# A change to a kernel

A Trainium2 kernel in Tile for eight cores. Each change is traced through the code before it is run; then its result is given, and at the end why.

## The inputs

From the reference program:

~~~python
D_MODEL = 1024
BATCH = 1
SEQ = 512
DEPTH = 2
GRID_W = 64
CTX_LEN = 256
D_MIX = D_MODEL
N_GROUPS_MIX = 4
GROUP_W = D_MIX // N_GROUPS_MIX
D_FF = 4 * D_MODEL
NORM_EPS = 1e-6
GN_EPS = 1e-5
CONV_K = 31
CONV_NORM_GROUPS = 4
RW_HEAD = 64
RW_HEADS = GROUP_W // RW_HEAD
RW_DECAY_LORA = 64
RW_A_LORA = 64
RW_GATE_LORA = 128
RW_LNX_EPS = 64e-5
POOL_WINDOWS = (2, 4, 8, 16)
POOL_CH = GROUP_W // len(POOL_WINDOWS)
MLA_HEADS = 4
MLA_NOPE = 64
MLA_ROPE = 32
MLA_V = 64
MLA_Q_RANK = 256
MLA_KV_RANK = 128
ROPE_BASE = 10000.0
Q_BLOCK = 128
N_CONV_IN = 2 * GROUP_W
N_POOL_IN = GROUP_W
N_Q_IN = MLA_Q_RANK
N_RW_IN = 3 * GROUP_W + RW_GATE_LORA + 2 * RW_DECAY_LORA + 2 * RW_A_LORA
N_KV_IN = MLA_KV_RANK + MLA_ROPE
OFF_POOL = N_CONV_IN
OFF_Q = OFF_POOL + N_POOL_IN
OFF_RW = OFF_Q + N_Q_IN
OFF_KV = OFF_RW + N_RW_IN
P_IN = OFF_KV + N_KV_IN
RW_R = 0
RW_K = GROUP_W
RW_V = 2 * GROUP_W
RW_G = 3 * GROUP_W
RW_W = RW_G + RW_GATE_LORA
RW_A = RW_W + 2 * RW_DECAY_LORA
~~~

The reference program's inputs, by name, type and shape, before any split over the cores:

~~~text
x: bfloat16 [1, 512, 1024]
c: bfloat16 [1, 1024]
ctx: bfloat16 [1, 256, 1024]
c_ctx: bfloat16 [1024]
ada_w: bfloat16 [2, 1024, 6144]
ada_b: bfloat16 [2, 6144]
norm1_g: bfloat16 [2, 1024]
norm2_g: bfloat16 [2, 1024]
w_in: bfloat16 [2, 1024, 2336]
w_out: bfloat16 [2, 1024, 1024]
conv_dw: bfloat16 [2, 31, 256]
conv_db: bfloat16 [2, 256]
conv_gn_g: bfloat16 [2, 256]
conv_gn_b: bfloat16 [2, 256]
conv_pw: bfloat16 [2, 256, 256]
pool_w: bfloat16 [2, 4, 64, 64]
pool_scale: bfloat16 [2, 256]
rw_mu_prev: bfloat16 [2, 1152]
rw_mu_next: bfloat16 [2, 1152]
rw_w0: bfloat16 [2, 2, 256]
rw_w2: bfloat16 [2, 2, 64, 256]
rw_a0: bfloat16 [2, 2, 256]
rw_a2: bfloat16 [2, 2, 64, 256]
rw_g2: bfloat16 [2, 128, 256]
rw_kk: bfloat16 [2, 256]
rw_ka: bfloat16 [2, 256]
rw_rk: bfloat16 [2, 4, 64]
rw_lnx_g: bfloat16 [2, 256]
rw_lnx_b: bfloat16 [2, 256]
mla_qn_g: bfloat16 [2, 256]
mla_wuq: bfloat16 [2, 256, 384]
mla_kvn_g: bfloat16 [2, 128]
mla_wukv: bfloat16 [2, 128, 512]
mlp_w1: bfloat16 [2, 1024, 4096]
mlp_w2: bfloat16 [2, 4096, 1024]
final_g: bfloat16 [1024]
~~~

## The kernel

This version passes the check below. Parts that the changes do not touch are left out, as marked.

~~~python
import contextlib
import numpy as np
import ml_dtypes
import concourse.bass as bass
from concourse import mybir
F = mybir.ActivationFunctionType
A = mybir.AluOpType
AX = mybir.AxisListType
BF = mybir.dt.bfloat16
F32 = mybir.dt.float32
G8 = [list(range(8))]
ALL8 = ("core_a", "core_b", "hbm")
HD = ("core_a", "core_b")
CDEC = 0.5 * float(np.exp(-0.5))
def input_shard_spec():
    return {
        "x": (None, ALL8, None),
        "ctx": (None, ALL8, None),
        "ada_w": (None, None, ALL8),
        "ada_b": (None, ALL8),
        "mlp_w1": (None, None, ALL8),
        "mlp_w2": (None, ALL8, None),
# ... lines 23 to 54 left out
        inv = np.zeros((128, 2, 96))
# ... lines 56 to 62 left out
        hp = (c // 2) % 2
        cf[c, 64 * hp:64 * hp + 64, 258] = 1.0
    return cb.astype(ml_dtypes.bfloat16), cf
def bc(ap, axis, n):
    a = ap.unsqueeze(axis)
    shp = list(a.shape)
    shp[axis] = n
    return a.broadcast_to(shp)
def kernel(tc, ins, outs):
    nc = tc.nc
    V, S, P, T, DQ = nc.vector, nc.scalar, nc.gpsimd, nc.tensor, nc.sync
# ... lines 74 to 79 left out
    QS = [slice(0, 64), slice(64, 128)]
    MAN = {mybir.EngineType.PE, mybir.EngineType.DVE, mybir.EngineType.Activation, mybir.EngineType.Pool}
    MAN2 = {mybir.EngineType.PE, mybir.EngineType.DVE, mybir.EngineType.Activation}
    SYNC = mybir.DependencyInfo(mybir.DependencyClass.Sync, mybir.DependencyReason.DATA)
    hd64 = (pid // 2) * 64
    d64 = (pid % 2) * 64
    with tc.sbuf_pool(name="sb", bufs=1) as sb, tc.psum_pool(name="pA", bufs=4) as pA, \
            tc.psum_pool(name="pB", bufs=2) as pB, tc.psum_pool(name="pC", bufs=2) as pC:
        def st(name, shape, dt=BF, tag=None):
            return sb.tile(list(shape), dt, name=name, tag=tag or name)
        def pa(dt=F32):
            return pA.tile([128, 512 if dt == F32 else 1024], dt, tag="a", name="psa")
        def pb(dt=F32):
            return pB.tile([128, 512 if dt == F32 else 1024], dt, tag="b", name="psb")
        def pc(dt=F32):
            return pC.tile([128, 512 if dt == F32 else 1024], dt, tag="c", name="psc")
        def mm(out, lhsT, rhs, start=True, stop=True):
            return T.matmul(out, lhsT, rhs, start=start, stop=stop, skip_group_check=True)
        def tr(out, in_, ident):
            return T.transpose(out, in_, ident)
        def act(out, in_, f, **k):
            return S.activation(out, in_, f, **k)
        def tt(out, a, b, op, eng=None):
            return (eng or V).tensor_tensor(out=out, in0=a, in1=b, op=op)
        def ts(out, a, s1, s2, op0, op1=A.bypass, eng=None):
            return (eng or V).tensor_scalar(out, a, s1, s2, op0, op1)
        def stt(out, a, s, b, op0, op1):
            return V.scalar_tensor_tensor(out=out, in0=a, scalar=s, in1=b, op0=op0, op1=op1)
        def exchange(pairs):
            with tc.collective(replica_groups=G8, shared_outs=[o for o, _, _ in pairs], sems=1) as cc:
                (recv,) = cc.sems
                inc = 0
                for o, i, k in pairs:
                    inc += cc.remote_dma_broadcast_einops(o, i, remote_sem=recv, **k)
                cc.wait_inc(recv, inc, acquire=[o for o, _, _ in pairs])
        cin = st("cin", [16, 128])
        DQ.dma_start(out=cin[0:8, :], in_=ins["c"][0].rearrange("(k p) -> k p", p=128))
        S.dma_start(out=cin[8:16, :], in_=ins["c_ctx"][:].rearrange("(k p) -> k p", p=128))
        ident = st("ident", [128, 128])
        S.dma_start(out=ident[:], in_=id_d[:, :])
        r128 = lambda ap: ap.rearrange("l (k p) -> k l p", p=128)
        RA = st("prowA", [32, 2, 128])
# ... lines 122 to 125 left out
        S.dma_start(out=RA[16:22], in_=r128(ins["ada_b"]))
        S.dma_start(out=RA[0:8], in_=r128(ins["norm1_g"]))
        S.dma_start(out=RA[8:16], in_=r128(ins["norm2_g"]))
# ... lines 129 to 137 left out
        TRI = cb[:, 0:128]
# ... lines 139 to 142 left out
        I2 = cb[:, 448:512]
# ... lines 144 to 187 left out
        SEG = ((0, 0, 64), (1, 64, 96))
        def load_params():
            R = st("prow", [85, 2, 128])
# ... lines 191 to 201 left out
            SW = {}
# ... lines 203 to 228 left out
        def load_poolw():
            for g in range(4):
                o = 64 * (g % 2)
                DQ.dma_start(out=SW["poolw"][o:o + 64, :, g // 2, o:o + 64], in_=ins["pool_w"][:, g].rearrange("l p c -> p l c"))
        def conv_diags(l, eng):
            cvd = st("cvd", [128, 62, 64])
            for j in range(0, 62, 16):
                n = min(16, 62 - j)
                tt(cvd[:, j:j + n, :], bc(I2, 1, n), bc(pars[:, l, j:j + n], 2, 64), A.mult, eng=eng)
            return cvd
        def load_in(l, dep=None):
            W = {}
            wi = ins["w_in"][l].rearrange("(k p) c -> p k c", p=128)
            W["rwg"] = st("w_rwg", [128, 8, 1152])
            for k in range(0, 8, 2):
                later(dep, W["rwg"][:, k:k + 2, :], wi[:, k:k + 2, 1024:2176])
            W["qkv"] = st("w_qkv", [128, 8, 416])
            later(dep, W["qkv"][:, :, 0:256], wi[:, :, 768:1024])
            later(dep, W["qkv"][:, :, 256:416], wi[:, :, 2176:2336])
            for nm in ("w2d", "a2d", "w0", "poolw"):
                W[nm] = SW[nm][:, l]
            return W
        def load_cp(l, W):
            wi = ins["w_in"][l].rearrange("(k p) c -> p k c", p=128)
            W["cp"] = st("w_cp", [128, 8, 768], tag="big2")
            for k in range(0, 8, 4):
                DQ.dma_start(out=W["cp"][:, k:k + 4, :], in_=wi[:, k:k + 4, 0:768])
        def later(dep, out, in_):
            d = DQ.dma_start(out=out, in_=in_)
            if dep is not None:
                tc.add_manual_dep(d.ins, dep.ins.name, SYNC, reason="weights behind the exchange")
        def load_mix(l, W, dep):
            W["wukv"] = st("wukv", [128, 512])
            later(dep, W["wukv"][:], ins["mla_wukv"][l])
            W["wuq"] = st("wuq", [128, 2, 384])
            later(dep, W["wuq"][:], ins["mla_wuq"][l].rearrange("(k p) c -> p k c", p=128))
            W["g2"] = st("g2", [128, 256])
            later(dep, W["g2"][:], ins["rw_g2"][l])
            W["pw"] = st("pw", [128, 2, 256])
            later(dep, W["pw"][:], ins["conv_pw"][l].rearrange("(k p) c -> p k c", p=128))
        def load_out(l, W, dep):
            W["out"] = st("w_out", [128, 8, 1024])
            wo = ins["w_out"][l].rearrange("(k p) c -> p k c", p=128)
            for k in range(0, 8, 2):
                later(dep, W["out"][:, k:k + 2, :], wo[:, k:k + 2, :])
        def load_mlp(l, W, dep):
            W["w1"] = st("w1", [128, 8, 512])
            w1 = ins["mlp_w1"][l].rearrange("(k p) c -> p k c", p=128)
            W["w2"] = st("w2", [128, 4, 1024])
            w2 = ins["mlp_w2"][l].rearrange("(k p) c -> p k c", p=128)
            for k in range(2):
                later(dep, W["w1"][:, 4 * k:4 * k + 4, :], w1[:, 4 * k:4 * k + 4, :])
            for k in range(2):
                later(dep, W["w2"][:, 2 * k:2 * k + 2, :], w2[:, 2 * k:2 * k + 2, :])
        def ada(l):
# ... lines 284 to 301 left out
            return m6, gm
        def rms_rep(n, pool=pa):
            sq = st("sq", [128, 8, 96])
            act(sq[:, :, 0:n], x[:, :, 0:n], F.Square)
# ... lines 306 to 317 left out
        def norm_mod(dst, pieces, gmi, m6, jb, n, done, lo=None):
# ... lines 319 to 323 left out
            R = rms_rep(n)
# ... lines 325 to 337 left out
            return last
        def resid(po, m0, nm, a0, pc, m6, jg):
            tmp = st("rtmp", [128, 8, 64], F32, tag="hid")
            for s, a, b in pc:
                t = tmp[:, 0:nm, 0:b - a]
                xs = x[:, m0:m0 + nm, a:b]
                tt(t, po[:, :, a - a0:b - a0], bc(m6[:, jg, m0:m0 + nm, s], 2, b - a), A.mult)
                last = tt(xs, xs, t, A.add)
            return last
        def layer(l, W, m6, gm, hooks):
            NT = 96 if l == 0 else 64
            HT = NT // 2
# ... lines 350 to 352 left out
            NB = 3 if l == 0 else 2
# ... lines 354 to 360 left out
            def fm(ps, j, w):
                for k in range(8):
                    wk = w(k)
                    if len(wk.shape) == 2:
                        mm(ps[:, 96 * j:96 * j + 96], wk, h[:, k, :], start=(k == 0), stop=(k == 7))
                    else:
                        for a in range(2):
                            mm(ps[64 * a:64 * a + 64, 96 * j:96 * j + 96], wk[:, a], h[:, k, :], start=(k == 0), stop=(k == 7))
# ... lines 369 to 397 left out
            with (tc.issue_after(hooks["prev"].ins) if hooks["prev"] else contextlib.nullcontext()):
                dgs = []
                for g in range(3):
                    M = 128
# ... lines 402 to 421 left out
            def rope(dst, src, nh, n, tmpname, eng=V):
                t1 = st(tmpname + "a", [96, nh, 32], F32)
                t2 = st(tmpname + "b", [96, nh, 32], F32)
                tt(t1[0:n], src, bc(cosT[0:n], 1, nh), A.mult, eng=eng)
                for a in range(2):
                    for j in range(2):
                        o, q_ = 16 * a + 8 * j, 16 * a + 8 * (1 - j)
                        tt(t2[0:n, :, o:o + 8], src[:, :, q_:q_ + 8], bc(sinT[0:n, o:o + 8], 1, nh), A.mult, eng=eng)
                tt(dst, t1[0:n], t2[0:n], A.add, eng=eng)
            def stack(dst, src, lo_at, eng=V):
                hi = [j for j in range(3) if j != lo_at]
                for j in hi:
                    eng.tensor_copy(dst[:, :, j, :], src)
                tt(dst[:, :, lo_at, :], src, dst[:, :, hi[0], :], A.subtract, eng=eng)
            kv = {}
            def kv_thread():
# ... lines 438 to 448 left out
                QN = st("QN", [128, 3, 2, 96])
# ... lines 450 to 470 left out
            def own_thread():
                tcg = st("tcg", [128, 192], F32)
                act(tcg[:], p3_[:, 192:384], F.Tanh, scale=0.5)
                stt(own[:, 0:2, :].rearrange("p a t -> p (a t)"), tcg[:], 1.0, p3_[:, 0:192], A.add, A.mult)
                yield
                p4_ = pc()
                for a in range(2):
                    fm(p4_, a, lambda k: W["cp"][:, k, 512 + 128 * a:640 + 128 * a])
                fm(p4_, 2, lambda k: wr[:, k, 768:896])
                S.copy(own[:, 2:5, :].rearrange("p a t -> p (a t)"), p4_[:, 0:288])
                exchange([(Eall[:, 1:9], own[:], dict(repeat="R p f t -> S p R f t"))])
            def groupnorm(src_ps, eps, nm):
                s6 = st(nm + "s6", [96, 4, 6], F32)
                mv = st(nm + "mv", [96, 4, 2], F32)
                for g in range(4):
                    V.bn_stats(s6[0:NT, g, :], src_ps[:, 64 * g:64 * g + 64])
                    V.bn_aggr(mv[0:NT, g, :], s6[0:NT, g, :])
                ve = st(nm + "ve", [96, 4], F32)
                ts(ve[0:NT], mv[0:NT, :, 1], eps, None, A.add)
                rs = st(nm + "rs", [96, 4], F32)
                tt(rs[0:NT], ve[0:NT], mhalf[0:NT, 0:4], A.pow, eng=P)
                xh = st(nm + "xh", [96, 256])
                for g in range(4):
                    ts(xh[0:NT, 64 * g:64 * g + 64], src_ps[:, 64 * g:64 * g + 64], mv[0:NT, g, 0:1], rs[0:NT, g:g + 1], A.subtract, A.mult)
                return xh
# ... lines 496 to 500 left out
            def pool_thread():
                def nslot(s, a):
                    return Eall[:, bass.ds(pid + s, 1), :, a:a + 15].rearrange("p o f t -> p (o f) t")
# ... lines 504 to 529 left out
                    tt(win[:, a, 0:NB], win[:, a, 0:NB], iv, A.mult, eng=P)
                    tt(dl[:, a, 0:NB], win[:, a, 0:NB], up[:, a, 0:NB, 15:47], A.subtract, eng=P)
                yield
                pp = pc()
                for a in range(2):
                    mm(pp[:, 96 * a:96 * a + NT], W["poolw"][:, a, :], dl[:, a, 0:NB].rearrange("p b t -> p (b t)"))
                for a in range(2):
                    act(ypl[:, a, 0:NT], pp[:, 96 * a:96 * a + NT], F.Copy, scale=par[:, 68 + a:69 + a])
                yd["ypl"] = ypl
                yield
# ... lines 540 to 549 left out
                sgt = st("sgt", [128, 96])
                ts(sgt[:, 0:NT], tg[:, 0:NT], 0.5, 0.5, A.mult, A.add)
                yield
                pgt = pc()
                for a in range(2):
                    mm(pgt[:, 96 * a:96 * a + NT], W["g2"][:, 128 * a:128 * a + 128], sgt[:, 0:NT])
                gate = st("gate", [128, 2, 96])
                S.copy(gate[:, :, 0:NT], pgt[:, 0:192].rearrange("p (h t) -> p h t", t=96)[:, :, 0:NT])
                yd["gate"] = gate
            def conv_thread():
                cv = st("cv", [128, 2, 96])
                pcv = pc()
                for a in range(2):
                    for j in range(31):
                        for q in QS:
                            mm(pcv[q, 96 * a:96 * a + NT], hooks["cvd"][q, 2 * j + a, :], uc[q, a, 0:NB, j:j + 32], start=(j == 0), stop=(j == 30))
                        if j % 6 == 5:
                            yield
                    act(cv[:, a, 0:NT], pcv[:, 96 * a:96 * a + NT], F.Identity, scale=0.5, bias=par[:, 62 + a:63 + a])
                yield
                pt = pc(BF)
                for a in range(2):
                    tr(pt[0:NT, 128 * a:128 * a + 128], cv[:, a, 0:NT], ident[:])
                yield
                xh = groupnorm(pt[0:NT, 0:256], 1e-5, "cg_")
                yield
                pt2 = pc(BF)
                for a in range(2):
                    tr(pt2[:, 96 * a:96 * a + NT], xh[0:NT, 128 * a:128 * a + 128], ident[0:NT, 0:NT])
                gh = st("gh", [128, 4], F32)
                ts(gh[:], par[:, 64:68], 0.5, None, A.mult)
                yield
                zc = st("zc", [128, 2, 96], F32)
# ... lines 583 to 589 left out
                yield
                ycv = st("ycv", [128, 2, 96])
                for m in range(2):
                    pcv = pc()
                    for a in range(2):
                        mm(pcv[:, 0:NT], W["pw"][:, a, 128 * m:128 * m + 128], scv[:, a, 0:NT], start=(a == 0), stop=(a == 1))
                    S.copy(ycv[:, m, 0:NT], pcv[:, 0:NT])
                yd["ycv"] = ycv
            def att_thread():
                QN, ckv, ckt, krT = kv["t"]
# ... lines 600 to 608 left out
                def hilo(dst, ps, direct=False):
                    if direct:
                        S.copy(dst[0], ps)
                        tt(dst[1], ps, dst[0], A.subtract)
                        return
                    f = st("hlf", [128, 2, 96], F32, tag="tcg")
                    S.copy(f[:, :, 0:NT], ps)
                    S.copy(dst[0], f[:, :, 0:NT])
                    tt(dst[1], f[:, :, 0:NT], dst[0], A.subtract, eng=P)
# ... lines 618 to 655 left out
                for hh in range(4):
                    tr(pt[0:96, 96 * hh:96 * hh + NT], qst[0:NT, hh].rearrange("p a c -> p (a c)"), ident[0:NT, 0:NT])
                qrT = st("qrT", [96, 4, 96])
                V.tensor_copy(qrT[:, :, 0:NT], pt[0:96, 0:384].rearrange("p (h t) -> p h t", t=96)[:, :, 0:NT])
                PT = st("PT", [96, 8, 384], tag="hid")
                NP = 384 if l == 0 else 256
                def score(dst, n_, hh, t0, t1, r0, r1, k0, k1):
                    a, b = ((qab[:, 0, hh, t0:t1], ckv[:, r0:r1, 0, k0:k1]), (qab[:, 1, hh, t0:t1], ckv[:, r0:r1, 0, k0:k1]),
                            (qab[:, 0, hh, t0:t1], ckv[:, r0:r1, 1, k0:k1]), (qrT[:, hh, t0:t1], krT[:, r0:r1, k0:k1]))[n_]
                    return mm(dst, a, b, start=(n_ == 0), stop=(n_ == 3))
                def softmax(parts, name, pr):
                    mx = st("mx" + name, [128, 3], F32)
                    sm = st("sm" + name, [128, 3], F32)
                    for i, (ps, d) in enumerate(parts):
                        V.tensor_reduce(mx[:, i:i + 1], ps, AX.X, A.max)
                        yield
                    if len(parts) == 2:
                        tt(mx[:, 0:1], mx[:, 0:1], mx[:, 1:2], A.max)
                    ts(mx[:, 2:3], mx[:, 0:1], -sc, None, A.mult)
                    for i, (ps, d) in enumerate(parts):
                        act(d, ps.rearrange("p (r t) -> p r t", r=d.shape[1]), F.Exp, scale=sc, bias=mx[:, 2:3], accum_out=sm[:, i:i + 1])
                        yield
                    if len(parts) == 2:
                        tt(sm[:, 0:1], sm[:, 0:1], sm[:, 1:2], A.add)
                    V.reciprocal(sm[:, 2:3], sm[:, 0:1])
                    return sm[:, 2:3]
                def flip(pr, o):
                    pt = pb(BF)
                    for r in range(8):
                        tr(pt[0:96, 128 * r:128 * r + 128], pr[:, r, :], ident[:])
                    V.tensor_copy(PT[:, :, o:o + 128], pt[0:96, :].rearrange("p (r t) -> p r t", r=8))
                yield
                inv = {}
                for hp in range(2):
                    s1, s2 = pb(), pb()
                    for s_, r_ in ((s1, 0), (s2, 4)):
                        for n_ in range(4):
                            for e in range(2):
                                score(s_[64 * e:64 * e + 64, 0:384], n_, 2 * hp + e, 0, 64, r_, r_ + 4, 0, 96)
                            if n_ % 2:
                                yield
                    pr = sb.tile([128, 8, 96], BF, name="pr", tag="pr", bufs=2)
                    inv[hp] = yield from softmax([(s1[:, 0:384], pr[:, 0:4, :]), (s2[:, 0:384], pr[:, 4:8, :])], f"l{hp}", pr)
                    yield
                    flip(pr, 128 * hp)
                    yield
                if l == 0:
                    s1 = pb()
                    for hh in range(4):
                        pass
                    for n_ in range(4):
                        for hh in range(4):
                            score(s1[32 * hh:32 * hh + 32, 0:256], n_, hh, 64, 96, 0, 8, 64, 96)
                    yield
                    prc = sb.tile([128, 8, 96], BF, name="pr", tag="pr", bufs=2)
                    P.memset(prc[:], 0.0)
                    inv[2] = yield from softmax([(s1[:, 0:256], prc[:, :, 64:96])], "c", prc)
                    yield
                    flip(prc, 256)
                yield
                pol = pb()
                for r in range(8):
                    mm(pol[:, 0:NP], ckt[:, r, :], PT[:, r, 0:NP], start=(r == 0), stop=(r == 7))
                ol = st("ol", [128, 384])
                S.copy(ol[:, 0:NP], pol[:, 0:NP])
                yield
                yat = st("yat", [128, 2, 96])
                po = pb()
                for hp in range(2):
                    for e in range(2):
                        hh = 2 * hp + e
                        mm(po[64 * e:64 * e + 64, 64 * hp:64 * hp + 64], ol[:, 64 * hh:64 * hh + 64], wkv4[:, hh, 1, :])
                yield
                yt = st("yt", [128, 3, 64])
                for hp in range(2):
                    act(yt[:, hp, :], po[:, 64 * hp:64 * hp + 64], F.Copy, scale=inv[hp])
                if l == 0:
                    poc = pb()
                    for hh in range(4):
                        mm(poc[32 * hh:32 * hh + 32, 0:64], ol[:, 256 + 32 * hh:288 + 32 * hh], wkv4[:, hh, 1, :])
                    act(yt[:, 2, :], poc[:, 0:64], F.Copy, scale=inv[2])
                for hp in range(2):
                    pt = pb(BF)
                    for e in range(2):
                        q = slice(64 * e, 64 * e + 64)
                        tr(pt[q, 0:64], yt[q, hp, :], ident[q, q])
                    S.copy(yat[:, hp, 0:64], pt[:, 0:64])
                if l == 0:
                    pt = pb(BF)
                    tr(pt[0:64, 0:128], yt[:, 2, :], ident[:])
                    for hh in range(4):
                        S.copy(yat[64 * (hh % 2):64 * (hh % 2) + 64, hh // 2, 64:96], pt[0:64, 32 * hh:32 * hh + 32])
                yd["yat"] = yat
            def runs(r, g, o, n):
                if o + 128 * n <= 771:
                    return pb3[r, g, o:o + 128 * n].rearrange("q (i u) -> q i u", u=128)[:, :, 0:64]
                return pb3[r, g, o - 64:o - 64 + 128 * n].rearrange("q (i u) -> q i u", u=128)[:, :, 64:128]
            def shift2(g):
                z = [pa(), pa()]
                for i0, n, o in ((0, 2, 0), (2, 4, 257)):
                    for t in range(3):
                        for p in range(2):
                            for r in range(2):
                                mm(z[r][QS[p], 64 * i0:64 * i0 + 64 * n], dgs[g][QS[r], t, :], runs(QS[r], g, o + 64 * p + t, n), start=(t == 0), stop=(t == 2))
                return z
            lo = slice(64, 128)
            DM, DC = 0, 0
            wsrc = hooks["wsrc"]
            SVf = st("SVf", [128, 12, 64])
            SVb = st("SVb", [128, 12, 64])
            BV = st("BV", [128, 12, 64])
# ... lines 767 to 819 left out
            EC = st("EC", [64, 6, 2], F32)
            ECf = st("ECf", [64, 12], F32)
            ECb = st("ECb", [64, 12], F32)
            YB = st("YB", [64, 2, 12, 64])
            threads = dict(kv=kv_thread(), own=own_thread(), pool=pool_thread(), conv=conv_thread(), att=att_thread(), val=value_thread())
            def fill(nm, n=1):
                for _ in range(n):
                    if next(threads[nm], 0) == 0:
                        return
            def drain():
                for _ in range(64):
                    fill("att")
                    fill("conv")
                    fill("pool")
            fill("kv", 2)
            fill("own")
            zw, za = shift2(0)
            fill("kv")
            th = st("th", [128, 384])
            act(th[:], zw[:, 0:384], F.Tanh)
# ... lines 840 to 883 left out
            tt(dD[:], bc(I2, 1, 6), bc(D2[:], 2, 64), A.mult)
            fill("kv", 2)
            pD = pa()
            for q in QS:
                mm(pD[q, 0:384], ones64[q, :], dD[q].rearrange("p i t -> p (i t)"))
            fill("own")
            av = st("av", [128, 384], tag="sgw")
            ts(av[:], tha[:], 0.5, 0.5, A.mult, A.add)
            uv = st("uv", [128, 384], tag="th")
# ... lines 893 to 900 left out
            AR = st("AR", [128, 6, 2, 64])
            BK = st("BK", [128, 6, 2, 64])
            At = AR[:, :, 0, :]
            Rt = AR[:, :, 1, :]
            rkd = st("rkd", [128, 384])
            tt(rkd[:], zrs[:], kd[:], A.mult, eng=P)
            def warm(ps, n):
                for _ in range(n):
                    mm(ps[:, 0:512], ident[:], wsrc[:, 0:512])
            def mmp(d, lhsT, rhs, i0=0, n=6):
                ps = pa()
                w = rhs(0, QS[0]).shape[-1]
                warm(ps, d)
                for i in range(i0, i0 + n):
                    for q in QS:
                        first = mm(ps[q, w * (i - i0):w * (i - i0) + w], lhsT(i, q), rhs(i, q))
                if d < 0:
                    hooks["gathered"](first)
                return ps[:, 0:w * n].rearrange("p (i t) -> p i t", t=w)
            sel = lambda t: (lambda i, q: t[q, i, :])
            flat2 = lambda t: (lambda i, q: t[q, i].rearrange("p a t -> p (a t)"))
            Q = st("Q0", [128, 6, 64])
            U = st("U0", [128, 6, 64])
            Uo = st("Uo", [128, 6, 64])
            AA = st("AA", [128, 6, 128])
            Z = st("Z0", [128, 6, 128])
# ... lines 927 to 937 left out
            for hh in range(2):
# ... lines 939 to 942 left out
                S.copy(zraw[:, sl, :], pus[hh])
            tt(M1[:], Q[:], bc(I2, 1, 6), A.add)
            tt(Uo[:], zraw[:, :, 0:64], bc(mUo, 1, 6), A.mult, eng=P)
            tt(Z[:, :, 0:64], zraw[:, :, 64:128], bc(mINC, 1, 6), A.mult, eng=P)
            tt(AA[:, :, 64:128], AA[:, :, 64:128], bc(mQA[:, 64:128], 1, 6), A.mult, eng=P)
            def ev(name, ps, eng, add=None):
                t = st(name, [128, 6, 64], tag=dict(N1="U0", NT1="Q0", N2="U2", NT2="Q2", NT4="U4", M2="tha", M3="kkr").get(name, name))
                if add is not None:
                    tt(t[:], ps, add[:], A.add)
                elif eng is S:
                    S.copy(t[:], ps)
                else:
                    V.tensor_copy(t[:], ps)
                return t
            def zstep(lhsT, Zi, name, neg=False):
                Zn = st(name, [128, 6, 128], tag=dict(Z2="Z0").get(name, name))
                for hh in range(2):
                    sl = slice(3 * hh, 3 * hh + 3)
                    pz = mmp(DM if hh == 0 else 0, sel(lhsT), sel(Zi), 3 * hh, 3)
                    if neg:
                        stt(Zn[:, sl, :], Zi[:, sl, :], -1.0, pz, A.mult, A.subtract)
                    else:
                        tt(Zn[:, sl, :], pz, Zi[:, sl, :], A.add)
                return Zn
# ... lines 967 to 984 left out
            N, NT_ = ev("N1", pn, S), ev("NT1", pnt, V)
# ... lines 986 to 993 left out
            Z2 = zstep(NT_, Z1, "Z2")
            fill("val")
            fill("att")
            NT4 = ev("NT4", mmp(DM, sel(N2), sel(NT2)), S)
            fill("val")
            fill("pool")
            Z3 = zstep(NT2, Z2, "Z1")
            fill("val")
            Z = zstep(NT4, Z3, "Z2", neg=True)
            fill("val")
            fill("val")
            Wt = st("Wt", [128, 12, 128])
            Wv = Wt[:].rearrange("q (g i p) t -> q g i p t", p=2, g=2)
            pwg = []
            for g in range(2):
                pws = [pc(), pc()] if g else [pa(), pa()]
                for ii in range(3):
                    for p in range(2):
                        mm(pws[p][:, 128 * ii:128 * ii + 128], ident[:], base[:, 6 * g + 2 * ii + p, :], start=(ii == 0), stop=False)
                pwg.append(pws)
            for g in range(2):
                pws = pwg[g]
# ... lines 1016 to 1023 left out
            ob = [3, 2, 1, 0] + list(range(11, 3, -1))
            pys = [pa(), pa()]
            begun = set()
            FILL = [("val", "conv"), ("val", "att"), ("val", "att"), ("att", "conv"), ("att", "conv"), ("att", "conv"), ("att", "pool"), ("att", "conv"), ("att", "pool"), ("att", "conv"), ("att", "pool")]
            def y_part(c, lhsT, rhs):
                b = c // 6
                mm(pys[b][0:64, 64 * (c % 6):64 * (c % 6) + 64], lhsT, rhs, start=(b not in begun), stop=True)
                begun.add(b)
            for n in range(12):
                cf_, cb_ = of[n], ob[n]
                if n < 11:
# ... lines 1035 to 1038 left out
                    mm(pbk[0:64, 0:64], Wt[:, cb_, 64:128], SVb[:, cb_, :])
                    act(SVb[0:64, ob[n + 1], :], pbk[0:64, 0:64], F.Copy, scale=ECb[:, cb_:cb_ + 1])
                y_part(cf_, SVf[:, cf_, :], Wt[:, cf_, 0:64])
                y_part(cb_, SVb[0:64, cb_, :], Wt[0:64, cb_, 0:64])
                if n < 11:
                    fill(FILL[n][0])
                    fill(FILL[n][1])
            S.copy(YB[:, 0, 0:6, :].rearrange("p c t -> p (c t)"), pys[0][0:64, 0:384])
            V.tensor_copy(YB[:, 0, 6:12, :].rearrange("p c t -> p (c t)"), pys[1][0:64, 0:384])
            YR = st("YR", [64, 8, 2, 96])
            prs = [(YR[:, :, a, 0:64], YB[:, a, 4:12, :], dict(rearrange="R v S t -> S v R t")) for a in range(2)]
            if l == 0:
                prs += [(YR[:, :, a, 64:96], YB[:, a, 0:4, :].rearrange("v c (u t) -> v (c u) t", t=32),
                         dict(rearrange="R v S t -> S v R t")) for a in range(2)]
            ms_.__exit__(None, None, None)
            ms_ = tc.manual_schedule(engines=MAN2)
            ms_.__enter__()
            exchange(prs)
            drain()
            ycv, ypl, yat = yd["ycv"], yd["ypl"], yd["yat"]
            nm = 512 // NT if l else 4
            pos = []
            def out_part(po, m0, parts, first):
                for m in range(m0, m0 + nm):
                    for k, src in parts:
                        mm(po[:, NT * (m - m0):NT * (m - m0) + NT], W["out"][:, k, 128 * m:128 * m + 128], src[:, k % 2, 0:NT],
                           start=(first and m == m0 and k == 0), stop=(k == 3))
            for m0 in range(0, 8, nm):
                pos.append(pb())
                out_part(pos[-1], m0, ((0, ycv), (1, ycv), (4, ypl), (5, ypl), (6, yat), (7, yat)), True)
            ms_.__exit__(None, None, None)
            yrp = pa()
            for hh in range(4):
                for d in range(2):
                    mm(yrp[0:NT, 64 * hh:64 * hh + 64], YR[:, 2 * hh + d, 0, 0:NT], I2[0:64, :], start=(d == 0), stop=(d == 1))
            xhr = groupnorm(yrp[0:NT, 0:256], 64e-5, "rg_")
            pbs = pa()
            for hh in range(4):
                for d in range(2):
                    mm(pbs[64 * (hh % 2):64 * (hh % 2) + 64, 96 * (hh // 2):96 * (hh // 2) + NT], I2[0:64, :], YR[:, 2 * hh + d, 1, 0:NT], start=(d == 0), stop=(d == 1))
            pt = pa(BF)
            for a in range(2):
                tr(pt[:, 96 * a:96 * a + NT], xhr[0:NT, 128 * a:128 * a + 128], ident[0:NT, 0:NT])
            yrw = st("yrw", [128, 2, 96])
            yrt = st("yrt", [128, 2, 96], F32)
            for a in range(2):
                act(yrt[:, a, 0:NT], pt[:, 96 * a:96 * a + NT], F.Identity, scale=par[:, 73 + a:74 + a], bias=par[:, 75 + a:76 + a])
                tt(yrt[:, a, 0:NT], yrt[:, a, 0:NT], pbs[:, 96 * a:96 * a + NT], A.add)
            tt(yrw[:, :, 0:NT], yrt[:, :, 0:NT], yd["gate"][:, :, 0:NT], A.mult)
            hooks["mixed"]()
            for i, po in enumerate(pos):
                out_part(po, nm * i, ((2, yrw), (3, yrw)), False)
                resid(po[:, 0:nm * NT].rearrange("p (m t) -> p m t", t=NT), nm * i, nm, 0, [sg for sg in SEG if sg[1] < NT], m6, 2)
            PCS = [[(0, 0, 48)], [(0, 48, 64), (1, 64, 96)]] if l == 0 else [[(0, 0, 32)], [(0, 32, 64)]]
            h2 = [st(f"h2_{c}", [128, 8, HT], tag=("kkn", "zks")[c]) for c in range(2)]
            NP8 = 64 * HT
            blk = [hflat[:, NP8 * c:NP8 * c + NP8].rearrange("p (r k t) -> p r k t", r=8, k=8) for c in range(2)]
            def send(c):
                exchange([(blk[c], h2[c][:], dict(repeat="R p k t -> S p R k t"))])
            n2last = norm_mod(lambda a, b: h2[a // HT][:, :, a % HT:a % HT + b - a], PCS, gm[:, 1], m6, 3, NT, send)
            hooks["normed2"](n2last)
            NC = 8 * HT
            hid = st("hid", [128, 4, 2, 8, HT])
            for c in range(2):
                for m in range(4):
# ... lines 1104 to 1108 left out
                    rl = sb.tile([128, 384], BF, name="rl", tag="rl", bufs=3)
# ... lines 1110 to 1136 left out
        def normed0(inst):
            with tc.issue_after(inst.ins):
                hk0["cvd"] = conv_diags(0, V)
        def gathered0(inst):
            load_out(0, W0, inst)
            aw1["t"] = st("ada_w", [128, 8, 768], tag="big2")
            src = ins["ada_w"][1].rearrange("(k p) c -> p k c", p=128)
            for m in range(3):
                later(inst, aw1["t"][:, :, 256 * m:256 * m + 256], src[:, :, 256 * m:256 * m + 256])
            load_mlp(0, W0, inst)
            nx["W"] = load_in(1, inst)
        def mixed0():
            nx["mod"] = ada(1)
        def gathered2_0(inst):
            load_mix(1, nx["W"], inst)
            load_out(1, nx["W"], inst)
        def normed2_0(inst):
            with tc.issue_after(inst.ins):
                hk1["cvd"] = conv_diags(1, V)
# ... lines 1156 to 1162 left out
        R = rms_rep(64)
# ... lines 1164 to 1168 left out
        pt = pa(BF)
# ... lines 1170 to 1177 left out
~~~

## The check

Each version is built for the chip and then run in the instruction-level simulator with its race detector on. The run must end, and the outputs must be finite and agree with the reference within bounds. A version can fail by a data race, a semaphore race, a deadlock, NaN or inf, wrong values, a read of memory that it has not written, or a refusal by the build. The simulator fills memory that was never written with NaN and refuses most reads of bytes that still belong to an earlier tile. Tile gives a tile its slot at its first write; tiles of one tag take their slots in the order in which the code first writes them, while other ready work may be reordered; a deadlock over slots is found when the kernel is built. The race detector takes semaphore waits and drains, with what follows from them, as order. Queue order serves between TensorE's matmuls and transposes, except in the row-tile case below; on another engine it does not order a compute instruction's write after an earlier compute instruction's read, whatever the distance. It also counts as data races, when nothing orders them, two engines on one PSUM bank and 32-partition quadrant, reads included; two matmuls from different row tiles of one tiling mode into one bank and quadrant; and two Pool instructions in which different Q7 cores both read or both write the same 16 partitions, the cores being counted from each operand's start partition. A wait on an engine's compute instruction covers its earlier compute instructions. Most reads of SBUF or PSUM bytes last written under another tensor's name are refused, padding included.

## Change 1, to the kernel above

~~~diff
--- before.py
+++ after.py
@@ -530,7 +530,7 @@
                     tt(win[:, a, 0:NB], win[:, a, 0:NB], iv, A.mult, eng=P)
                     tt(dl[:, a, 0:NB], win[:, a, 0:NB], up[:, a, 0:NB, 15:47], A.subtract, eng=P)
                 yield
-                pp = pc()
+                pp = pa()
                 for a in range(2):
                     mm(pp[:, 96 * a:96 * a + NT], W["poolw"][:, a, :], dl[:, a, 0:NB].rearrange("p b t -> p (b t)"))
                 for a in range(2):
@@ -550,7 +550,7 @@
                 sgt = st("sgt", [128, 96])
                 ts(sgt[:, 0:NT], tg[:, 0:NT], 0.5, 0.5, A.mult, A.add)
                 yield
-                pgt = pc()
+                pgt = pa()
                 for a in range(2):
                     mm(pgt[:, 96 * a:96 * a + NT], W["g2"][:, 128 * a:128 * a + 128], sgt[:, 0:NT])
                 gate = st("gate", [128, 2, 96])
@@ -567,13 +567,13 @@
                             yield
                     act(cv[:, a, 0:NT], pcv[:, 96 * a:96 * a + NT], F.Identity, scale=0.5, bias=par[:, 62 + a:63 + a])
                 yield
-                pt = pc(BF)
+                pt = pa(BF)
                 for a in range(2):
                     tr(pt[0:NT, 128 * a:128 * a + 128], cv[:, a, 0:NT], ident[:])
                 yield
                 xh = groupnorm(pt[0:NT, 0:256], 1e-5, "cg_")
                 yield
-                pt2 = pc(BF)
+                pt2 = pa(BF)
                 for a in range(2):
                     tr(pt2[:, 96 * a:96 * a + NT], xh[0:NT, 128 * a:128 * a + 128], ident[0:NT, 0:NT])
                 gh = st("gh", [128, 4], F32)
@@ -590,7 +590,7 @@
                 yield
                 ycv = st("ycv", [128, 2, 96])
                 for m in range(2):
-                    pcv = pc()
+                    pcv = pa()
                     for a in range(2):
                         mm(pcv[:, 0:NT], W["pw"][:, a, 128 * m:128 * m + 128], scv[:, a, 0:NT], start=(a == 0), stop=(a == 1))
                     S.copy(ycv[:, m, 0:NT], pcv[:, 0:NT])
@@ -658,7 +658,6 @@
                 qrT = st("qrT", [96, 4, 96])
                 V.tensor_copy(qrT[:, :, 0:NT], pt[0:96, 0:384].rearrange("p (h t) -> p h t", t=96)[:, :, 0:NT])
                 PT = st("PT", [96, 8, 384], tag="hid")
-                NP = 384 if l == 0 else 256
                 def score(dst, n_, hh, t0, t1, r0, r1, k0, k1):
                     a, b = ((qab[:, 0, hh, t0:t1], ckv[:, r0:r1, 0, k0:k1]), (qab[:, 1, hh, t0:t1], ckv[:, r0:r1, 0, k0:k1]),
                             (qab[:, 0, hh, t0:t1], ckv[:, r0:r1, 1, k0:k1]), (qrT[:, hh, t0:t1], krT[:, r0:r1, k0:k1]))[n_]
@@ -679,15 +678,29 @@
                         tt(sm[:, 0:1], sm[:, 0:1], sm[:, 1:2], A.add)
                     V.reciprocal(sm[:, 2:3], sm[:, 0:1])
                     return sm[:, 2:3]
-                def flip(pr, o):
-                    pt = pb(BF)
+                def flip(pr, o, pool):
+                    pt = pool(BF)
                     for r in range(8):
                         tr(pt[0:96, 128 * r:128 * r + 128], pr[:, r, :], ident[:])
                     V.tensor_copy(PT[:, :, o:o + 128], pt[0:96, :].rearrange("p (r t) -> p r t", r=8))
-                yield
-                inv = {}
-                for hp in range(2):
-                    s1, s2 = pb(), pb()
+                yat = st("yat", [128, 2, 96])
+                ol = st("ol", [128, 384])
+                yt = st("yt", [128, 3, 64])
+                yd["yat"] = yat
+                def out_rows(pool, c, n, inv, put):
+                    pol = pool()
+                    for r in range(8):
+                        mm(pol[:, 0:128], ckt[:, r, :], PT[:, r, 128 * c:128 * c + 128], start=(r == 0), stop=(r == 7))
+                    S.copy(ol[:, 128 * c:128 * c + 128], pol[:, 0:128])
+                    yield
+                    po = pool()
+                    for i in range(128 // n):
+                        mm(po[n * i:n * i + n, 0:64], ol[:, 128 * c + n * i:128 * c + n * i + n], wkv4[:, i if n == 32 else 2 * c + i, 1, :])
+                    act(yt[:, c, :], po[:, 0:64], F.Copy, scale=inv)
+                    yield
+                    put(pool(BF))
+                def pair(hp, sp, pool):
+                    s1, s2 = sp(), sp()
                     for s_, r_ in ((s1, 0), (s2, 4)):
                         for n_ in range(4):
                             for e in range(2):
@@ -695,57 +708,35 @@
                             if n_ % 2:
                                 yield
                     pr = sb.tile([128, 8, 96], BF, name="pr", tag="pr", bufs=2)
-                    inv[hp] = yield from softmax([(s1[:, 0:384], pr[:, 0:4, :]), (s2[:, 0:384], pr[:, 4:8, :])], f"l{hp}", pr)
+                    inv = yield from softmax([(s1[:, 0:384], pr[:, 0:4, :]), (s2[:, 0:384], pr[:, 4:8, :])], f"l{hp}", pr)
+                    flip(pr, 128 * hp, pool)
                     yield
-                    flip(pr, 128 * hp)
-                    yield
-                if l == 0:
-                    s1 = pb()
-                    for hh in range(4):
-                        pass
+                    def put(pt):
+                        for e in range(2):
+                            q = slice(64 * e, 64 * e + 64)
+                            tr(pt[q, 0:64], yt[q, hp, :], ident[q, q])
+                        S.copy(yat[:, hp, 0:64], pt[:, 0:64])
+                    yield from out_rows(pool, hp, 64, inv, put)
+                def context(pool):
+                    s1 = pool()
                     for n_ in range(4):
                         for hh in range(4):
                             score(s1[32 * hh:32 * hh + 32, 0:256], n_, hh, 64, 96, 0, 8, 64, 96)
                     yield
                     prc = sb.tile([128, 8, 96], BF, name="pr", tag="pr", bufs=2)
                     P.memset(prc[:], 0.0)
-                    inv[2] = yield from softmax([(s1[:, 0:256], prc[:, :, 64:96])], "c", prc)
+                    inv = yield from softmax([(s1[:, 0:256], prc[:, :, 64:96])], "c", prc)
+                    flip(prc, 256, pool)
                     yield
-                    flip(prc, 256)
-                yield
-                pol = pb()
-                for r in range(8):
-                    mm(pol[:, 0:NP], ckt[:, r, :], PT[:, r, 0:NP], start=(r == 0), stop=(r == 7))
-                ol = st("ol", [128, 384])
-                S.copy(ol[:, 0:NP], pol[:, 0:NP])
-                yield
-                yat = st("yat", [128, 2, 96])
-                po = pb()
-                for hp in range(2):
-                    for e in range(2):
-                        hh = 2 * hp + e
-                        mm(po[64 * e:64 * e + 64, 64 * hp:64 * hp + 64], ol[:, 64 * hh:64 * hh + 64], wkv4[:, hh, 1, :])
-                yield
-                yt = st("yt", [128, 3, 64])
-                for hp in range(2):
-                    act(yt[:, hp, :], po[:, 64 * hp:64 * hp + 64], F.Copy, scale=inv[hp])
+                    def put(pt):
+                        tr(pt[0:64, 0:128], yt[:, 2, :], ident[:])
+                        for e in range(2):
+                            S.copy(yat[64 * e:64 * e + 64, :, 64:96], pt[0:64, 0:128].rearrange("p (h e t) -> p h e t", e=2, t=32)[:, :, e, :])
+                    yield from out_rows(pool, 2, 32, inv, put)
+                threads["h0"] = pair(0, pb, pb)
+                threads["h1"] = pair(1, pc, pc)
                 if l == 0:
-                    poc = pb()
-                    for hh in range(4):
-                        mm(poc[32 * hh:32 * hh + 32, 0:64], ol[:, 256 + 32 * hh:288 + 32 * hh], wkv4[:, hh, 1, :])
-                    act(yt[:, 2, :], poc[:, 0:64], F.Copy, scale=inv[2])
-                for hp in range(2):
-                    pt = pb(BF)
-                    for e in range(2):
-                        q = slice(64 * e, 64 * e + 64)
-                        tr(pt[q, 0:64], yt[q, hp, :], ident[q, q])
-                    S.copy(yat[:, hp, 0:64], pt[:, 0:64])
-                if l == 0:
-                    pt = pb(BF)
-                    tr(pt[0:64, 0:128], yt[:, 2, :], ident[:])
-                    for hh in range(4):
-                        S.copy(yat[64 * (hh % 2):64 * (hh % 2) + 64, hh // 2, 64:96], pt[0:64, 32 * hh:32 * hh + 32])
-                yd["yat"] = yat
+                    threads["hc"] = context(pb)
             def runs(r, g, o, n):
                 if o + 128 * n <= 771:
                     return pb3[r, g, o:o + 128 * n].rearrange("q (i u) -> q i u", u=128)[:, :, 0:64]
@@ -759,7 +750,7 @@
                                 mm(z[r][QS[p], 64 * i0:64 * i0 + 64 * n], dgs[g][QS[r], t, :], runs(QS[r], g, o + 64 * p + t, n), start=(t == 0), stop=(t == 2))
                 return z
             lo = slice(64, 128)
-            DM, DC = 0, 0
+            DM, DC, RWO = 0, 0, 4
             wsrc = hooks["wsrc"]
             SVf = st("SVf", [128, 12, 64])
             SVb = st("SVb", [128, 12, 64])
@@ -826,11 +817,6 @@
                 for _ in range(n):
                     if next(threads[nm], 0) == 0:
                         return
-            def drain():
-                for _ in range(64):
-                    fill("att")
-                    fill("conv")
-                    fill("pool")
             fill("kv", 2)
             fill("own")
             zw, za = shift2(0)
@@ -886,7 +872,6 @@
             pD = pa()
             for q in QS:
                 mm(pD[q, 0:384], ones64[q, :], dD[q].rearrange("p i t -> p (i t)"))
-            fill("own")
             av = st("av", [128, 384], tag="sgw")
             ts(av[:], tha[:], 0.5, 0.5, A.mult, A.add)
             uv = st("uv", [128, 384], tag="th")
@@ -904,6 +889,7 @@
             Rt = AR[:, :, 1, :]
             rkd = st("rkd", [128, 384])
             tt(rkd[:], zrs[:], kd[:], A.mult, eng=P)
+            fill("own")
             def warm(ps, n):
                 for _ in range(n):
                     mm(ps[:, 0:512], ident[:], wsrc[:, 0:512])
@@ -945,6 +931,7 @@
             tt(Uo[:], zraw[:, :, 0:64], bc(mUo, 1, 6), A.mult, eng=P)
             tt(Z[:, :, 0:64], zraw[:, :, 64:128], bc(mINC, 1, 6), A.mult, eng=P)
             tt(AA[:, :, 64:128], AA[:, :, 64:128], bc(mQA[:, 64:128], 1, 6), A.mult, eng=P)
+            fill("pool")
             def ev(name, ps, eng, add=None):
                 t = st(name, [128, 6, 64], tag=dict(N1="U0", NT1="Q0", N2="U2", NT2="Q2", NT4="U4", M2="tha", M3="kkr").get(name, name))
                 if add is not None:
@@ -996,17 +983,17 @@
             fill("att")
             NT4 = ev("NT4", mmp(DM, sel(N2), sel(NT2)), S)
             fill("val")
-            fill("pool")
             Z3 = zstep(NT2, Z2, "Z1")
             fill("val")
+            fill("conv")
             Z = zstep(NT4, Z3, "Z2", neg=True)
-            fill("val")
-            fill("val")
+            fill("val", 2)
+            fill("conv")
             Wt = st("Wt", [128, 12, 128])
             Wv = Wt[:].rearrange("q (g i p) t -> q g i p t", p=2, g=2)
             pwg = []
             for g in range(2):
-                pws = [pc(), pc()] if g else [pa(), pa()]
+                pws = [pb(), pb()] if g else [pa(), pa()]
                 for ii in range(3):
                     for p in range(2):
                         mm(pws[p][:, 128 * ii:128 * ii + 128], ident[:], base[:, 6 * g + 2 * ii + p, :], start=(ii == 0), stop=False)
@@ -1024,7 +1011,7 @@
             ob = [3, 2, 1, 0] + list(range(11, 3, -1))
             pys = [pa(), pa()]
             begun = set()
-            FILL = [("val", "conv"), ("val", "att"), ("val", "att"), ("att", "conv"), ("att", "conv"), ("att", "conv"), ("att", "pool"), ("att", "conv"), ("att", "pool"), ("att", "conv"), ("att", "pool")]
+            FILL = [("val", "conv"), ("val", "att"), ("h0",), ("h0",), ("h0",), ("h0", "pool"), ("h0", "conv"), ("h0", "conv", "pool"), ("h0", "conv"), ("h0", "conv", "pool"), ("h0", "conv", "conv")]
             def y_part(c, lhsT, rhs):
                 b = c // 6
                 mm(pys[b][0:64, 64 * (c % 6):64 * (c % 6) + 64], lhsT, rhs, start=(b not in begun), stop=True)
@@ -1041,10 +1028,33 @@
                 y_part(cf_, SVf[:, cf_, :], Wt[:, cf_, 0:64])
                 y_part(cb_, SVb[0:64, cb_, :], Wt[0:64, cb_, 0:64])
                 if n < 11:
-                    fill(FILL[n][0])
-                    fill(FILL[n][1])
+                    for nm in FILL[n]:
+                        fill(nm)
             S.copy(YB[:, 0, 0:6, :].rearrange("p c t -> p (c t)"), pys[0][0:64, 0:384])
             V.tensor_copy(YB[:, 0, 6:12, :].rearrange("p c t -> p (c t)"), pys[1][0:64, 0:384])
+            def rwkv_out_thread():
+                yrp = pa()
+                for hh in range(4):
+                    for d in range(2):
+                        mm(yrp[0:NT, 64 * hh:64 * hh + 64], YR[:, 2 * hh + d, 0, 0:NT], I2[0:64, :], start=(d == 0), stop=(d == 1))
+                xhr = groupnorm(yrp[0:NT, 0:256], 64e-5, "rg_")
+                yield
+                pbs = pa()
+                for hh in range(4):
+                    for d in range(2):
+                        mm(pbs[64 * (hh % 2):64 * (hh % 2) + 64, 96 * (hh // 2):96 * (hh // 2) + NT], I2[0:64, :], YR[:, 2 * hh + d, 1, 0:NT], start=(d == 0), stop=(d == 1))
+                yield
+                pt = pa(BF)
+                for a in range(2):
+                    tr(pt[:, 96 * a:96 * a + NT], xhr[0:NT, 128 * a:128 * a + 128], ident[0:NT, 0:NT])
+                yield
+                yrw = st("yrw", [128, 2, 96])
+                yrt = st("yrt", [128, 2, 96], F32)
+                for a in range(2):
+                    act(yrt[:, a, 0:NT], pt[:, 96 * a:96 * a + NT], F.Identity, scale=par[:, 73 + a:74 + a], bias=par[:, 75 + a:76 + a])
+                    tt(yrt[:, a, 0:NT], yrt[:, a, 0:NT], pbs[:, 96 * a:96 * a + NT], A.add)
+                tt(yrw[:, :, 0:NT], yrt[:, :, 0:NT], yd["gate"][:, :, 0:NT], A.mult)
+                yd["yrw"] = yrw
             YR = st("YR", [64, 8, 2, 96])
             prs = [(YR[:, :, a, 0:64], YB[:, a, 4:12, :], dict(rearrange="R v S t -> S v R t")) for a in range(2)]
             if l == 0:
@@ -1054,7 +1064,12 @@
             ms_ = tc.manual_schedule(engines=MAN2)
             ms_.__enter__()
             exchange(prs)
-            drain()
+            hooks["mixed"]()
+            threads["rwo"] = rwkv_out_thread()
+            for n in range(40):
+                for nm in ("h1", "h0", "hc", "conv", "pool", "rwo"):
+                    if nm in threads and (nm != "rwo" or n >= RWO):
+                        fill(nm)
             ycv, ypl, yat = yd["ycv"], yd["ypl"], yd["yat"]
             nm = 512 // NT if l else 4
             pos = []
@@ -1066,29 +1081,11 @@
             for m0 in range(0, 8, nm):
                 pos.append(pb())
                 out_part(pos[-1], m0, ((0, ycv), (1, ycv), (4, ypl), (5, ypl), (6, yat), (7, yat)), True)
-            ms_.__exit__(None, None, None)
-            yrp = pa()
-            for hh in range(4):
-                for d in range(2):
-                    mm(yrp[0:NT, 64 * hh:64 * hh + 64], YR[:, 2 * hh + d, 0, 0:NT], I2[0:64, :], start=(d == 0), stop=(d == 1))
-            xhr = groupnorm(yrp[0:NT, 0:256], 64e-5, "rg_")
-            pbs = pa()
-            for hh in range(4):
-                for d in range(2):
-                    mm(pbs[64 * (hh % 2):64 * (hh % 2) + 64, 96 * (hh // 2):96 * (hh // 2) + NT], I2[0:64, :], YR[:, 2 * hh + d, 1, 0:NT], start=(d == 0), stop=(d == 1))
-            pt = pa(BF)
-            for a in range(2):
-                tr(pt[:, 96 * a:96 * a + NT], xhr[0:NT, 128 * a:128 * a + 128], ident[0:NT, 0:NT])
-            yrw = st("yrw", [128, 2, 96])
-            yrt = st("yrt", [128, 2, 96], F32)
-            for a in range(2):
-                act(yrt[:, a, 0:NT], pt[:, 96 * a:96 * a + NT], F.Identity, scale=par[:, 73 + a:74 + a], bias=par[:, 75 + a:76 + a])
-                tt(yrt[:, a, 0:NT], yrt[:, a, 0:NT], pbs[:, 96 * a:96 * a + NT], A.add)
-            tt(yrw[:, :, 0:NT], yrt[:, :, 0:NT], yd["gate"][:, :, 0:NT], A.mult)
-            hooks["mixed"]()
+            yrw = yd["yrw"]
             for i, po in enumerate(pos):
                 out_part(po, nm * i, ((2, yrw), (3, yrw)), False)
                 resid(po[:, 0:nm * NT].rearrange("p (m t) -> p m t", t=NT), nm * i, nm, 0, [sg for sg in SEG if sg[1] < NT], m6, 2)
+            ms_.__exit__(None, None, None)
             PCS = [[(0, 0, 48)], [(0, 48, 64), (1, 64, 96)]] if l == 0 else [[(0, 0, 32)], [(0, 32, 64)]]
             h2 = [st(f"h2_{c}", [128, 8, HT], tag=("kkn", "zks")[c]) for c in range(2)]
             NP8 = 64 * HT
~~~

### Trace

**1. The diff, hunk by hunk.**
- `pp`, `pgt`, conv's `pt`, `pt2` and its last `pcv` move from tag "c" (2 banks) to tag "a" (4 banks).
- `NP` and one `yield` go. `flip` takes a pool. `yat`, `ol`, `yt` are made once in `att_thread`.
- Attention splits into `pair(0, pb, pb)`, `pair(1, pc, pc)` and, for l == 0, `context(pb)`, kept as threads h0, h1, hc.
- `RWO = 4` is added and `drain` removed.
- The second `fill("own")` moves below `rkd`. The first `fill("pool")` moves up, and two `fill("conv")` calls appear before the scan.
- `pws` for g = 1 moves from tag "c" to tag "b". `FILL` is rewritten.
- The RWKV output becomes `rwkv_out_thread`. `hooks["mixed"]()` moves before the merged loop, and the manual schedule now runs to the end of `resid`.

**2. Moved own fill.** The second segment writes `p4_` from `W["cp"]`, `wr` and `h`, then exchanges. Could `big2` be reloaded first? `gathered0` makes the new `big2` tile, and it is called from `mmp`, which is defined after the new `fill("own")`. The old tile's readers are therefore coded first. The earlier pool fill still follows this exchange. Pool thread's hidden tags cannot be checked.

**3. The "c" banks up to the scan.** Conv's first fill writes `pcv`, which keeps one bank until the `act` after j = 30 of a = 1. The `pws` pair would need both "c" banks, but it is now `[pb(), pb()]`. Does att hold a "b" bank across a yield there? Lines 618 to 655 are left out, so this is open. Lines 1035 to 1038 hide `pbk`'s pool as well. Conv already held a "c" bank and attention both "b" banks during the old scan.

**4. Does "h0" exist at n = 2?** Only the end of `att_thread` sets `threads["h0"]`, and a missing key would raise. The last printed att fill is at n = 1, and the removed `yield` shortens att by one segment. The total number of att segments and fills lies partly in missing lines. Not decidable from print.

**5. h0 in the scan.** Yields of `pair`: two for s1, two for s2, two after reduces, two after Exp, one after `flip`, then two in `out_rows`. The 9 fills at n = 2..10 give:
- n = 2, 3: s1;
- n = 4, 5: s2;
- n = 6, 7: reduces;
- n = 8, 9: Exp;
- n = 10: reciprocal and `flip`.

The flip's `pb(BF)` needs one "b" bank. s1 was last read by the Exp at n = 8, so a bank frees.

**6. h1 against conv on tag "c".** Printed conv fills before the merged loop number 2, then 1 (n = 0), then 1 each at n = 6..9 and 2 at n = 10, which is 9. Conv yields at j = 5, 11, 17, 23, 29 for each a, so fill 9 stops at a = 1, j = 23.
- Merged n = 0: h1 writes s1 in the free bank; conv reaches j = 29.
- n = 1: h1 finishes s1; conv runs j = 30 and its `act`, the last reader of `pcv`.
- n = 2: h1's first write of s2.

Does PE in program order block? The reader that frees the bank is coded before s2's write on PE and ACT, so no cycle forms. Were conv one or more fills further behind, s2 would wait for a later instruction. The count leaves exactly enough, and any hidden conv fill only helps.

**7. Tag "b" in the merged loop.** n = 0: h0 writes and copies `pol`; hc writes its s1. n = 1: h0 `po`, read by `act`. n = 2: h0 `put`, and hc's Exp reads s1. n = 3: hc flips. At most hc's s1 plus one transient tile are live. Afterwards the two `pos` tiles (l = 0: `nm = 4`; l = 1: 8, one tile) take both.

**8. Tag "a".** `pys` are copied out before the loop. Held across segments are conv's `pt` (n = 2 to 3) or `pt2` (from n = 4), `pbs` (n = 5 to 7) and rwo's `pt` (n = 6 to 7). That is at most three, and `pp`, `pgt` and the final `pcv` tiles are read in their own segment. Four banks suffice. During the scan `pys` hold two, and the transients share the other two.

**9. Tag "pr", bufs=2.** First writes run h0 (scan n = 8), prc memset (merged n = 1), h1 Exp (n = 6). The third needs one of the two slots free, and h0's `flip` came at scan n = 10. `prc` is fully zeroed before Exp writes 64:96. No wait points forward.

**10. Values.** `PT[:, r, 128c:128c+128]` is exactly what `flip(pr, 128c)` wrote. For n = 64, head `2c + i`; for n = 32, head `i`; both equal the old hh. The context copy takes columns 64h + 32e for hh = 2h + e, to partition 64e and plane h: shape [64, 2, 32] on both sides, same placement as the four old copies. `act` reads PSUM and writes SBUF, which ScalarE may do. `ol` and `yt` slices are written by each thread before its own reads. For l = 1 nothing reads `yat` above 64.

**11. PSUM flags and banks.** `po` uses default start on disjoint column tiles. In `yrp` and `pbs` d is inner, so a later start only clears bits of finished sums. The Trainium skill's PSUM page says `first_mm` clears bits and not data, so finished columns stay. `pt[q, 0:64]` transposes write different quadrants for different row tiles. Live tiles of h0, h1 and conv hold separate banks, and Tile orders two engines' accesses to the bank of one tile.

**12. rwo.** It begins at n = 4, so its last segment is n = 7, reading `yd["gate"]`. Pool thread must be finished by then. It gets 4 printed fills plus merged n = 0..7, before rwo in each round, so 12. Printed yields are three; lines 504 to 529 and 540 to 549 hide the rest. Twelve leaves wide room. `YR` is assigned before the generator runs, and `cc.wait_inc` acquires it. Names "cg_" and "rg_" keep the norms' tiles apart.

**13. `ada(1)` earlier.** It now runs while PT (tag "hid") and conv's `pcv` are live. Layer 0's `m6` was already live with it in the old order. Should a temporary of ada use "hid" or both "c" banks, a cycle would arise; its body is left out. Its weights were issued in `gathered0`.

**14. Longer manual region and `nm`.** `for nm in FILL[n]` is overwritten by `nm = 512 // NT if l else 4` before `out_part` runs. `resid`'s `rtmp` takes "hid" after PT's last `pol` matmul. h1 needs 12 fills and the loop gives 40, so all threads end.

**15. Weighing.** No printed line produces a fault. The riskiest new access is h1's s2 write in tag "c"; conv's `act(cv[:, a, 0:NT], ...)` at merged n = 1 closes it. The remaining risk is a build-time slot cycle through ada or att's hidden lines, or a missing thread key. A pass is expected.

Verdict before the run: it passes the check (chance of passing: 75 in 100).

### Result

The version passed the check.

## Why change 1 passed

A near version deadlocked:

~~~text
concourse.bass_interp.DeadlockException: Deadlock detected!
Tile psc_1339 (needed by I-1341, InstMatmult from kernel.py::97) is waiting for a slot of tag 'c' of pool 'pC' (bufs=2); all of that tag's slots are held by psc_1260, psc_1338.
If the tiles on a line above must be live at the same time, raise bufs= for their tag or give some of them another tag.
Core 0, ins I-1342, InstMatmult from kernel.py::97 deadlocked waiting for instruction I-1341, InstMatmult from kernel.py::97 to start in instruction I-1342
Core 0, ins I-1343, InstMatmult from kernel.py::97 deadlocked waiting for instruction I-1342, InstMatmult from kernel.py::97 to start in instruction I-1343
[cut]
~~~

From that version to this one:

~~~diff
--- before.py
+++ after.py
@@ -994,5 +994,5 @@
             pwg = []
             for g in range(2):
-                pws = [pc(), pc()] if g else [pa(), pa()]
+                pws = [pb(), pb()] if g else [pa(), pa()]
                 for ii in range(3):
                     for p in range(2):
~~~

The tightest place is tag "c", with `bufs=2`. The change adds two `fill("conv")` calls ahead of `pwg`. Conv's `pcv` keeps one bank until `act(cv[:, a, 0:NT], ...)` for a = 1, many fills later. Only one "c" bank is then free, while the g = 1 trip needs two tiles that are both live until their later use.

The passing version writes `pws = [pb(), pb()] if g else [pa(), pa()]`, so that pair never asks for "c". The near version still has `[pc(), pc()]`. Its message says `psc_1339` waits for a slot held by `psc_1260` and `psc_1338`. Likely `psc_1260` is conv's `pcv`, and `psc_1338` and `psc_1339` are the two `pws` tiles, written in turn by `for p in range(2)`. The `act` that would free `pcv` follows further conv matmuls, which are coded behind the blocked one. Before the change, conv's first printed fill came at scan n = 0, after the `pws` matmuls, which protected the same line.

The rule, from the check's statement and the message, is that a tile takes its slot at its first write and the tag has two slots. The later claim on "c", `threads["h1"] = pair(1, pc, pc)`, fits too: conv's tenth and eleventh fills end `pcv` at merged n = 1, and h1 first writes s2 at n = 2.

On a chip. No chip run of this version is shown, and a pass in the simulator leaves that open.

The trace in hindsight. Step 3 decided it: it says the `pws` pair "would need both "c" banks", which is the near version's deadlock, and closes it with `[pb(), pb()]`. Step 6 closes the second claim on "c"; recounted, 2 + 1 + 4 + 2 = 9 conv fills precede the merged loop.

The pass settles what steps 3, 4, 12 and 13 left open through left-out lines: attention does not block the `pws` pair on "b", "h0" exists at n = 2, `yd["gate"]` is set in time, and the earlier `ada` closes no slot cycle. Those steps rested on unseen lines and could not be closed from print.

To carry over. When a generator's fill is moved ahead of other PSUM work, list the tiles it holds across its yields and check that the work now coded between still finds enough free slots of the same tag.
